# A change to a kernel

A Trainium2 kernel in raw Bass. Each change is traced through the code before it is run; then its result is given, and at the end why.

## The inputs

From the reference program:

~~~python
D_MODEL = 1024
BATCH = 1
SEQ = 1024
DEPTH = 2
GRID_W = 64
CTX_LEN = 256
HEAD_DIM = 64
ROPE_THETA = 10000.0
NORM_EPS = 1e-6
Q_BLOCK = 128
MIX_WIDTH = D_MODEL
A_HEADS = (MIX_WIDTH // 2) // (2 * HEAD_DIM)
A_QK = A_HEADS * 2 * HEAD_DIM
A_VDIM = 2 * HEAD_DIM
A_WIDTH = A_HEADS * A_VDIM
B_HEADS = (MIX_WIDTH // 2) // HEAD_DIM
B_WIDTH = B_HEADS * HEAD_DIM
NA_ROWS = 8
NA_COLS = 16
EVEN_IN = 2 * A_QK + A_WIDTH + 3 * B_WIDTH
C_HEADS = (MIX_WIDTH // 2) // HEAD_DIM
C_KV_HEADS = 2
C_REP = C_HEADS // C_KV_HEADS
C_Q = C_HEADS * HEAD_DIM
C_KV = C_KV_HEADS * HEAD_DIM
WINDOW = 128
D_HEADDIM = 64
D_INNER = MIX_WIDTH // 2
D_HEADS = D_INNER // D_HEADDIM
D_GROUPS = 2
D_HPG = D_HEADS // D_GROUPS
D_STATE = 128
D_CONV = 5
D_XBC = D_INNER + 2 * D_GROUPS * D_STATE
SSD_CHUNK = 128
ODD_IN = C_Q + 2 * C_KV + D_XBC + D_INNER + 2 * D_HEADS
N_EXPERTS = 16
EXPERT_FF = D_MODEL
CAPACITY_FACTOR = 2
~~~

The reference program's inputs, by name, type and shape:

~~~text
x: float32 [1, 1024, 1024]
c: float32 [1, 1024]
ctx: float32 [1, 256, 1024]
c_ctx: float32 [1024]
l0_w_mod: float32 [1024, 6144]
l0_b_mod: float32 [6144]
l0_g_pre_mix: float32 [1024]
l0_g_post_mix: float32 [1024]
l0_g_pre_ffn: float32 [1024]
l0_g_post_ffn: float32 [1024]
l0_w_in: float32 [1024, 3072]
l0_w_out: float32 [1024, 1024]
l0_lam_q1: float32 [64]
l0_lam_k1: float32 [64]
l0_lam_q2: float32 [64]
l0_lam_k2: float32 [64]
l0_subln_g: float32 [128]
l0_rpb: float32 [8, 15, 31]
l0_w_router: float32 [1024, 16]
l0_w_gate: float32 [16, 1024, 1024]
l0_w_up: float32 [16, 1024, 1024]
l0_w_down: float32 [16, 1024, 1024]
l1_w_mod: float32 [1024, 6144]
l1_b_mod: float32 [6144]
l1_g_pre_mix: float32 [1024]
l1_g_post_mix: float32 [1024]
l1_g_pre_ffn: float32 [1024]
l1_g_post_ffn: float32 [1024]
l1_w_in: float32 [1024, 2320]
l1_w_out: float32 [1024, 1024]
l1_sinks: float32 [8]
l1_conv_w: float32 [5, 1, 1024]
l1_conv_b: float32 [1024]
l1_a_log_f: float32 [8]
l1_a_log_b: float32 [8]
l1_dt_bias_f: float32 [8]
l1_dt_bias_b: float32 [8]
l1_d_skip: float32 [8]
l1_gnorm_g: float32 [512]
l1_w_router: float32 [1024, 16]
l1_w_gate: float32 [16, 1024, 1024]
l1_w_up: float32 [16, 1024, 1024]
l1_w_down: float32 [16, 1024, 1024]
~~~

## The kernel

This version passes the check below. Parts that the changes do not touch are left out, as marked.

~~~python
from contextlib import ExitStack
import math
import concourse.bass as bass
from concourse import mybir
F32 = mybir.dt.float32
I32 = mybir.dt.int32
U32 = mybir.dt.uint32
ALU = mybir.AluOpType
ACT = mybir.ActivationFunctionType
AX = mybir.AxisListType
P = 128
BANK = 512
D = 1024
KD = D // P
SEQ, CTX = 1024, 256
NTX, NTC = SEQ // P, CTX // P
# ... lines 17 to 22 left out
HD = 64
START = 1
SCALE = HD ** -0.5
class Signals:
# ... lines 27 to 29 left out
    def new(self):
        self.count += 1
        return self.stack.enter_context(self.nc.semaphore(f"signal{self.count}"))
# ... lines 33 to 47 left out
class Stage:
# ... lines 49 to 53 left out
    def sb(self, name, shape, dt=F32):
        return self.stack.enter_context(self.nc.sbuf_tensor(f"{self.name}_{name}", shape, dt))
    def ps(self, name, shape, dt=F32):
        return self.stack.enter_context(self.nc.psum_tensor(f"{self.name}_{name}_ps", shape, dt))
    def sem(self, name):
        s = Stage.signals.take()
        self.sems.append(s)
        return s
    def renew(self, sp):
        Stage.signals.renew(sp)
    def pool_sem(self, K, name):
        return K.stack.enter_context(self.nc.semaphore(f"{self.name}_{name}"))
# ... lines 66 to 69 left out
class Ahead:
    def __init__(self, nc, K, name, side=None):
        self.nc, self.K, self.name, self.side, self.stack = nc, K, name, side, ExitStack()
    def __enter__(self):
        return self
    def sb(self, name, shape, dt=F32):
        return self.stack.enter_context(self.nc.sbuf_tensor(f"{self.name}_{name}", shape, dt, side=self.side))
    def sem(self, name):
        return Stage.signals.take()
# ... lines 79 to 83 left out
        self.eng, self.sem, self.before, self.base, self.n = eng, sem, 0, 0, 0
# ... lines 85 to 89 left out
        self.before, self.n, self.per = self.before + self.n, 0, per
# ... lines 91 to 109 left out
class FirstLoads(Ahead):
    SLOTS = 4
    HALF = NT // 2
# ... lines 113 to 139 left out
class RestOfModulation:
    SLOTS = 4
    def __init__(self, nc, st, K, rest, accs, name="mod", places=None, w_in=None):
# ... lines 143 to 151 left out
        self.w_in = [st.sem(f"{name}_w_in{s}") for s in range(self.slots)] if w_in is None else w_in
# ... lines 153 to 158 left out
        for a, (_, b_mod, _) in enumerate(self.rest):
# ... lines 160 to 197 left out
class AttentionAhead(Ahead):
    PREP = [(which, list(range(j, min(j + 4, NT)))) for which in range(2) for j in range(0, NT, 4)]
    def __init__(self, nc, K, proj, rope, subln_g, lam_vectors):
        super().__init__(nc, K, "attn_a_ahead", side="right")
        sb, sem = self.sb, self.sem
# ... lines 203 to 207 left out
        self.rope_in, self.const_in, self.rope_done, self.t_done, self.t_out, self.dve_step, self.pool_step = (sem(n) for n in (
# ... lines 209 to 211 left out
    def load_constants(self, eng):
# ... lines 213 to 215 left out
        for j, vec in enumerate(self.lam_vectors):
            eng.dma_start(self.lv[:, j, :], vec.rearrange("(a n) -> a n", a=1).broadcast_to([P, HD])).then_inc(self.const_in, 16)
# ... lines 218 to 230 left out
    def turn(self, pe, T, at):
        which, tiles = self.PREP[at]
        rotated, raw = ((self.qr, self.q), (self.kr, self.k))[which]
        pe.wait_ge(self.rope_done, START + 2)
        if at >= 2:
            pe.wait_ge(self.t_out, START + at - 1)
# ... lines 237 to 239 left out
    def turned(self, act, T, at):
        which, tiles = self.PREP[at]
        act.wait_ge(self.t_done, START + at + 1)
        to = (self.qT, self.kT)[which][0][:, tiles[0] * P:(tiles[-1] + 1) * P]
        self.nc.scalar.activation(to, T[at % 2][:, 0:len(tiles), :].rearrange("p a b -> p (a b)"), ACT.Copy,
                                  scale=SCALE if which == 0 else 1.0).then_inc(self.t_out, 1)
def project(nc, K, begun, following, res, mod, w_in, proj, window_bias):
    ROUNDS = w_in.shape[1] // BANK
    SLOTS, ORDER, PAIRS = FirstLoads.SLOTS, FirstLoads.ORDER, FirstLoads.HALF
    HALF, COLS = KD // 2, BANK // 2
# ... lines 250 to 253 left out
    with Stage(nc, "proj0") as st:
# ... lines 255 to 266 left out
        Z, W = st.ps("z", [P, BANK]), st.ps("w", [P, BANK])
        T = tp[0]
# ... lines 269 to 286 left out
        with nc.Block() as block:
# ... lines 288 to 320 left out
            def _(act):
# ... lines 322 to 328 left out
                def normed(i):
# ... lines 330 to 338 left out
                    nc.scalar.activation(xn[:, i % 2], xt[:, s], ACT.Copy, scale=ms[:, i:i + 1]).then_inc(xn_done, 1)
                def keep(b):
                    act.wait_ge(mm_done, START + b * STEPS + 1)
                    after(act, dve_out, 3 * b)
                    nc.scalar.activation(kept[:, 0], X[b % 2][:, left], ACT.Copy).then_inc(act_out, 1)
                    act.wait_ge(mm_done, START + b * STEPS + 2)
                    nc.scalar.activation(kept[:, 1], Z[:, left], ACT.Copy).then_inc(act_out, 1)
                    act.wait_ge(mm_done, START + b * STEPS + 3)
                    nc.scalar.activation(kept[:, 2], X[b % 2][:, left], ACT.Copy).then_inc(act_out, 1)
                def last_quarter(b):
# ... lines 349 to 352 left out
                    nc.scalar.activation(ob[:, b % 2, 1, left], X[b % 2][:, left], ACT.Copy).then_inc(act_out, 1)
# ... lines 354 to 388 left out
            def _(pe):
# ... lines 390 to 397 left out
                def step(b, n):
# ... lines 399 to 401 left out
                    if n == 0:
# ... lines 403 to 408 left out
                        to, by, at = x, [hT[:, k, a] for k in range(HALF)], [w[:, s, k, left] for k in range(HALF)]
                    elif n == 1:
# ... lines 411 to 418 left out
                        to, by, at = Z, [rows[:, 0, k, sums] for k in range(HALF)], [cols[:, s, 0, k, :] for k in range(HALF)]
                    elif n == 2:
# ... lines 421 to 423 left out
                        to, by, at = x, [rows[:, 1, k, sums] for k in range(HALF)], [cols[:, s, 1, k, :] for k in range(HALF)]
                    elif n == 3:
                        pe.wait_ge(act_out, START + 4 * b + 2)
                        to, by, at = Z, [rows[:, 2, k, sums] for k in range(HALF)], [w[:, s, HALF + k, right] for k in range(HALF)]
                    elif n == 4:
                        pe.wait_ge(act_out, START + 4 * b + 3)
                        to, by, at = x, [hT[:, k, c] for k in range(HALF)], [w[:, s, k, right] for k in range(HALF)]
                    elif n == 5:
                        after(pe, dve_out, 3 * b)
                        to, by, at = W, [hT[:, HALF + k, a] for k in range(HALF)], [w[:, s, HALF + k, left] for k in range(HALF)]
                    else:
# ... lines 435 to 437 left out
                        to, by, at = x, [hT[:, HALF + k, c] for k in range(HALF)], [cols[:, s, 2, k, :] for k in range(HALF)]
# ... lines 439 to 557 left out
class Constants:
    def __init__(self, nc, stack):
        self.stack = stack
        self.ident = stack.enter_context(nc.sbuf_tensor("ident", [P, P], F32))
# ... lines 562 to 564 left out
        with Stage(nc, "const") as st:
            filled = st.sem("filled")
            with nc.Block() as block:
                @block.gpsimd
                def _(pool):
                    nc.gpsimd.memset(self.neg_half[:], -0.5).then_inc(filled, 1)
                    nc.gpsimd.memset(self.eps[:], EPS).then_inc(filled, 1)
                    nc.gpsimd.memset(self.ident[:], 0.0).then_inc(filled, 1)
# ... lines 573 to 578 left out
    to = dst[:].rearrange("p t (n two) -> p t n two", two=2)
# ... lines 580 to 585 left out
def differential_attention(nc, K, first, following, proj, layer_idx, out, rest):
    H = 4
    V0 = 2 * BANK
    LAM_INIT = 0.8 - 0.6 * math.exp(-0.3 * layer_idx)
    ITEMS = H * NT
    AHEAD = 3
    SLOTS = 3
# ... lines 593 to 597 left out
    def rounds(t):
        first, n = (0, NT) if t < NTX else (NTX, NTC)
        return [list(range(j, min(j + 4, first + n))) for j in range(first, first + n, 4)]
    PREP = first.PREP
# ... lines 602 to 604 left out
    chunk_at, turn_at = [0], [len(PREP)]
# ... lines 606 to 608 left out
    with Stage(nc, "attn_a") as st:
# ... lines 610 to 617 left out
        aT = st.sb("aT", [P, NT, P])
# ... lines 619 to 628 left out
        S = [[st.ps(f"s{s}{m}", [P, BANK]) for m in range(2)] for s in range(2)]
        T = [st.ps(f"t{s}", [P, 4, P]) for s in range(2)]
        O = st.ps("o", [P, BANK])
        const_in, rope_done, t_done, t_out, q_in, k_in = first.const_in, first.rope_done, first.t_done, first.t_out, first.q_in, first.k_in
        (s_done, r_done, c_done, a_done, o_done, o_out, lam_sum, lam_exp, dve_step, pool_step) = (st.sem(n) for n in (
# ... lines 634 to 641 left out
        with nc.Block() as block:
            @block.sync
            def _(sp):
                def load_qk(h):
                    if h >= 2:
                        sp.wait_ge(t_done, START + turn_at[(h - 2) * NT + len(PREP) + 1])
                    first.load_qk(sp, h)
                def load_v(h):
                    if h >= 2:
                        sp.wait_ge(o_done, START + (h - 1) * NT)
# ... lines 652 to 668 left out
            def _(pool):
                link = Link(pool, pool_step)
                def rotate(h, sources):
                    s = h % 2
                    for src, dst, loaded in sources:
                        pool.wait_ge(loaded[s], START + 16 * (h // 2 + 1))
                        pool.wait_ge(t_done, START + turn_at[(h - 1) * NT] if h >= 2 else START + len(PREP))
                        rotate_pairs(nc.gpsimd, link, src[s], dst, cos, sin, t1, t2)
                        pool.sem_inc(rope_done, 1)
                def normalise(h, first=0, end=NT):
                    s, n = h % 2, end - first
                    part = ob[:, s, first:end]
                    pool.wait_ge(o_out, START + h * NT + end)
# ... lines 682 to 685 left out
                    pool.dma_start(out.rearrange("(t p) n -> p t n", p=P)[:, first:end, h * P:(h + 1) * P], part).then_inc(stored[s], 16)
# ... lines 687 to 700 left out
            def _(act):
                act.wait_ge(lam_sum, START + 1)
                nc.scalar.activation(ls[:], ls[:], ACT.Exp).then_inc(lam_exp, 1)
                def prep_out(h, which, tiles, at):
# ... lines 705 to 707 left out
                    here = T[at % 2][:, 0:len(tiles), :].rearrange("p a b -> p (a b)")
                    if h == H and which == 0 and tiles[0] < NTX:
                        to, here = following.by_block_of_queries(to), following.by_block_of_queries(here, of_rows=True)
                    nc.scalar.activation(to, here, ACT.Copy, scale=SCALE if which == 0 else 1.0).then_inc(t_out, 1)
# ... lines 712 to 718 left out
                def transposed(n, j):
                    tiles, at = rounds(n % NT)[j], turn_at[n] + j
                    act.wait_ge(t_done, START + at + 1)
                    nc.scalar.activation(aT[:, tiles[0]:tiles[-1] + 1, :], T[at % 2][:, 0:len(tiles), :], ACT.Copy).then_inc(t_out, 1)
                def output(n):
                    h, t = divmod(n, NT)
                    act.wait_ge(o_done, START + n + 1)
# ... lines 726 to 729 left out
                    nc.scalar.activation(sq[:, n % 2], O[:, 0:P], ACT.Square, scale=r[:, n % 4, 0:1],
                                         accum_out=ms[:, h % 2, t:t + 1]).then_inc(o_out, 1)
# ... lines 732 to 756 left out
            def _(dve):
# ... lines 758 to 774 left out
                def reciprocals(n):
                    for m in range(2):
                        dve.wait_ge(exp_done[m], START + n + 1)
                    if n >= 4:
                        dve.wait_ge(o_out, START + n - 3)
# ... lines 780 to 784 left out
                def combine(n):
# ... lines 786 to 788 left out
                    if n >= 2:
                        dve.wait_ge(t_done, START + turn_at[n - 2] + len(rounds((n - 2) % NT)))
# ... lines 791 to 819 left out
            def _(pe):
                def prepare(h, which, tiles, at):
# ... lines 822 to 828 left out
                    pe.wait_ge(t_out, START + at - 1)
# ... lines 830 to 832 left out
                def score(n, j):
                    h, t = divmod(n, NT)
                    i, first, (c, w) = chunk_at[n] + j, keys(t)[0], chunks(t)[j]
                    if j == 0:
                        pe.wait_ge(t_out, START + (turn_at[(h - 1) * NT + len(PREP) + 1] if h else len(PREP)))
# ... lines 838 to 840 left out
                    for m in range(2):
                        mm = nc.tensor.matmul(S[i % 2][m][:, 0:w], qT[h % 2][m * HD:(m + 1) * HD, t * P:(t + 1) * P],
                                              kT[h % 2][m * HD:(m + 1) * HD, first + c:first + c + w], start=True, stop=True)
                    mm.then_inc(s_done, 1)
                def turn_round(n, j):
                    t, at = n % NT, turn_at[n] + j
                    if j == 0:
                        pe.wait_ge(a_done, START + n + 1)
                    pe.wait_ge(t_out, START + at - 1)
                    for i, kt in enumerate(rounds(t)[j]):
                        c = kt * P - keys(t)[0]
                        mm = nc.tensor.transpose(T[at % 2][:, i, :], a[:, n % 2, c:c + P], K.ident[:])
                    mm.then_inc(t_done, 1)
                def weigh_values(n, j):
# ... lines 855 to 857 left out
                    pe.wait_ge(t_out, START + turn_at[n] + j + 1)
                    if j == 0 and n >= 1:
                        pe.wait_ge(o_out, START + n)
                    last = rounds(t)[-1][-1]
                    for kt in rounds(t)[j]:
                        mm = nc.tensor.matmul(O[:, 0:P], aT[:, kt, :], v[:, h % 2, kt, :], start=(kt * P == keys(t)[0]), stop=(kt == last))
                    if kt == last:
                        mm.then_inc(o_done, 1)
# ... lines 866 to 868 left out
                for n in range(ITEMS):
                    ahead = n + AHEAD
                    todo = [j for j in range(len(chunks(ahead % NT)))] if ahead < ITEMS else []
                    turns = len(rounds(n % NT))
# ... lines 873 to 878 left out
                    for which, tiles in prep_of(n):
                        prepare(n // NT + 1, which, tiles, turn_at[n] + turns)
# ... lines 881 to 887 left out
GRID = 64
LINE, BIASES = 96, 8 * 15
ROWS_IN, COLS_IN = 8, 16
# ... lines 891 to 895 left out
class WindowBias:
# ... lines 897 to 905 left out
    def spread(self, sp):
# ... lines 907 to 909 left out
        for h in range(8):
            last = 1 if h == 7 else 0
            sp.dma_start(table[:, h * 15 * LINE:(h + 1) * 15 * LINE + last], zeros[:, 0:15 * LINE + last]).then_inc(self.cleared, 16)
# ... lines 913 to 922 left out
        for h in range(8):
# ... lines 924 to 926 left out
            for j, c in enumerate(BIAS_BLOCKS):
# ... lines 928 to 945 left out
class NearAhead(Ahead):
# ... lines 947 to 963 left out
    def load_bias(self, eng, i, to, done):
        for half in range(2):
            for r in range(ROWS_IN):
                row = ROWS_IN * half + r
                seen = min(max(row - 4, 0), 8)
                at, rel = (seen - 4 * half) * KEY_COLS, (seen - row + 7) * KEY_COLS
# ... lines 970 to 972 left out
class BandAhead(Ahead):
# ... lines 974 to 978 left out
    def load_qk(self, sp):
        for h2 in range(2):
            sp.dma_start(self.q[:, 0:NTX, h2 * HD:(h2 + 1) * HD], self.rows[:, 0:NTX, h2 * 4 * HD:(h2 * 4 + 1) * HD]).then_inc(self.q_in, 16)
        sp.dma_start(self.k[:], self.rows[:, :, BANK:BANK + P]).then_inc(self.k_in, 16)
class MixAhead(Ahead):
# ... lines 984 to 992 left out
    def load_chunk(self, eng, k, to, done):
        if k in self.from_rows or self.from_turned[0]:
            eng.dma_start(to[:], self.w_out[k * P:(k + 1) * P, :]).then_inc(done, 16)
        else:
            for m in range(2):
                first = (m * 4 + k) * HD
                eng.dma_start(to[m * HD:(m + 1) * HD, :], self.w_out[first:first + HD, :]).then_inc(done, 16)
# ... lines 1000 to 1002 left out
def local_attention(nc, K, kind, proj, sinks=None, first=None, following=None):
    near = kind == "near"
    PAIRS = 4
    NL = 3
    W = NL * P + CTX
    NQ = NT if near else NTX
    ITEMS = PAIRS * NQ
    AHEAD = 3
    SLOTS = 4
    HEADS = 2 if near else 1
    VT = 4 * BLOCKS_ACROSS + NTC if near else NT
# ... lines 1014 to 1019 stand in the diff
        if near:
            half, c = divmod(t, BLOCKS_ACROSS)
            return 3 * half + (0, 1, 1, 2)[c]
        return {0: 0, 7: 2}.get(t, 1)
    def span(t):
# ... lines 1025 to 1033 stand in the diff
        return local + ([(ctx, SEQ + ctx - NL * P, c + w - ctx)] if c + w > ctx else [])
    def rounds(t):
# ... lines 1036 to 1043 stand in the diff
    PREP = Q_PREP + K_PREP if near else Q_PREP
    FIRST = [] if near else Q_PREP + K_PREP
    def tile(n):
        return (n + NTX) % NQ if near else n % NQ
    def prep_of(n):
        i, t = divmod(n, NQ)
        return [PREP[t - 1]] if i + 1 < PAIRS and 1 <= t <= len(PREP) else []
    chunk_at, turn_at = [0], [len(FIRST)]
    for n in range(ITEMS):
        chunk_at.append(chunk_at[n] + len(chunks(tile(n))))
        turn_at.append(turn_at[n] + len(rounds(tile(n))) + len(prep_of(n)))
    def prepared(i):
        return turn_at[(i - 1) * NQ + len(PREP) + 1] if i else len(FIRST)
    def turned_by(engine, at):
        return (at + 1 - engine) // 2
    with Stage(nc, "attn_" + kind) as st:
        v = st.sb("v", [P, BUFS, VT, P])
        if near:
            q, k = [first.q, st.sb("q", [P, NT, P])], [first.k, st.sb("k", [P, NT, P])]
            qT, kT = [first.qT, st.sb("qT", [P, ROWS])], [first.kT, st.sb("kT", [P, ROWS])]
        else:
            q, k = [first.q, st.sb("q1", [P, NT, P])], [first.k]
# ... lines 1066 to 1087 stand in the diff
        rows = proj.rearrange("(t p) n -> p t n", p=P)
        if near:
            bias_in = [first.bias_in, st.sem("bias_in")]
        else:
            sunk = st.sem("sunk")
            sink = st.sb("sink", [P, 2, PAIRS])
            nsink = st.sb("nsink", [P, 2, PAIRS])
        with nc.Block() as block:
            @block.sync
            def _(sp):
                def load_qk(i):
                    s = i % 2
                    if i >= (3 if near else 2):
                        sp.wait_ge(t_done, START + prepared(i - 2))
                    if near:
                        sp.dma_start(q[s][:], rows[:, :, Q0 + i * P:Q0 + (i + 1) * P]).then_inc(q_in[s], 16)
                        sp.dma_start(k[s][:], rows[:, :, K0 + i * P:K0 + (i + 1) * P]).then_inc(k_in[s], 16)
                    else:
                        for h2 in range(2):
                            at = Q0 + (h2 * PAIRS + i) * HD
                            sp.dma_start(q[s][:, 0:NQ, h2 * HD:(h2 + 1) * HD], rows[:, 0:NQ, at:at + HD]).then_inc(q_in[s], 16)
# ... lines 1109 to 1113 left out
                def load_v(i):
                    if i >= 2:
                        sp.wait_ge(o_done, START + (i - 1) * NQ)
# ... lines 1117 to 1123 left out
                if not near:
# ... lines 1125 to 1133 left out
                for i in range(PAIRS):
                    if i + 2 < PAIRS:
                        load_qk(i + 2)
                        if near:
# ... lines 1138 to 1143 left out
            def _(pool):
                link = Link(pool, pool_step)
                if near:
                    nc.gpsimd.memset(bias[1][:], NEG).then_inc(ready, 1)
                else:
# ... lines 1149 to 1169 left out
                    for n in range(ITEMS):
                        sink_column(n)
            def copy_turned(eng, at, to, here, scale):
                if at % 2 == 0:
                    eng.wait_ge(t_done, START + at + 1)
                    nc.scalar.activation(to, here, ACT.Copy, scale=scale).then_inc(t_out[0], 1)
                else:
                    eng.wait_ge(t_done, START + at + 1)
                    nc.vector.tensor_scalar(to, here, scale, None, ALU.mult).then_inc(t_out[1], 1)
            def prep_out(eng, i, which, tiles, at):
                to = (qT[i % 2], kT[i % BUFS])[which][:, tiles[0] * P:(tiles[-1] + 1) * P]
                here = T[at % 3][:, 0:len(tiles), :].rearrange("p a b -> p (a b)")
                if near and which == 0 and tiles[0] < NTX:
                    to, here = first.by_block_of_queries(to), first.by_block_of_queries(here, of_rows=True)
                copy_turned(eng, at, to, here, SCALE if which == 0 else 1.0)
            def turned(eng, n, j):
# ... lines 1186 to 1191 stand in the diff
                def exp(n, m):
                    s, (first, end) = n % SLOTS, span(tile(n))
                    act.wait_ge(copied[m], START + chunk_at[n + 1])
                    if n >= SLOTS:
                        act.wait_ge(r_done, START + n - SLOTS + 1)
                    if not near:
                        act.wait_ge(sunk, START + n + 1)
# ... lines 1199 to 1209 stand in the diff
                for n in range(AHEAD - 1):
                    exp(n, 0)
                    exp(n, 1)
# ... lines 1213 to 1220 stand in the diff
                            turned(act, n, j)
                    if waiting:
                        exp(ahead, waiting.pop(0))
                    if 3 in mine:
                        turned(act, n, 3)
                    for m in waiting:
                        exp(ahead, m)
                    for which, tiles in prep_of(n):
# ... lines 1229 to 1235 stand in the diff
                def scores(n, j, m):
                    s, (c, w) = n % SLOTS, chunks(tile(n))[j]
                    i, pair = chunk_at[n] + j, n // NQ
                    dve.wait_ge(s_done, START + i + 1)
                    if not near and n % NQ == 0 and j == 0 and m == 0:
                        dve.wait_ge(ready, START + 1)
                    if near and tile(n) == 0 and j == 0 and m == 0:
                        dve.wait_ge(bias_in[pair % 2], START + 16 * 4 * ROWS_IN * (pair // 2 + 1))
                    if j >= 1:
                        dve.wait_ge(copied[m], START + i)
                        first = nmx[:, s, m:m + 1]
                    else:
# ... lines 1248 to 1254 stand in the diff
                        nc.vector.tensor_tensor_reduce(e[:, s, m, c:c + w], S[i % 2][m][:, 0:w],
                                                       bias[pair % BUFS][:, m % HEADS, bias_class(tile(n)), c:c + w], -1.0, first,
                                                       ALU.add, ALU.min, nmx[:, s, m:m + 1]).then_inc(copied[m], 1)
                def reciprocals(n):
                    for m in range(2):
                        dve.wait_ge(exp_done[m], START + n + 1)
                    if n >= 4:
                        dve.wait_ge(o_out, START + n - 3)
                    nc.vector.reciprocal(r[:, n % 4, :], sums[:, n % SLOTS, :]).then_inc(r_done, 1)
                    dve.wait_ge(r_done, START + n + 1)
# ... lines 1265 to 1272 stand in the diff
                        here, by = (x.rearrange("p (r w) -> p r w", w=COLS_IN) for x in (here, by))
                    nc.vector.tensor_tensor(to, here, by, ALU.mult).then_inc(o_out, 1)
                for at, (which, tiles) in enumerate(FIRST):
                    if at % 2 == 1:
                        prep_out(dve, 0, which, tiles, at)
                for n in range(AHEAD):
# ... lines 1279 to 1282 left out
                for n in range(ITEMS):
                    ahead = n + AHEAD
                    todo = list(range(len(chunks(tile(ahead))))) if ahead < ITEMS else []
                    mine = [j for j in range(len(rounds(tile(n)))) if (turn_at[n] + j) % 2 == 1]
# ... lines 1287 to 1296 left out
                    if n + 1 < ITEMS:
# ... lines 1298 to 1301 left out
                    for which, tiles in prep_of(n):
                        at = turn_at[n + 1] - 1
                        if at % 2 == 1:
                            prep_out(dve, n // NQ + 1, which, tiles, at)
                output(ITEMS - 1)
            @block.tensor
            def _(pe):
                def slot_free(at):
                    if at >= 3:
                        pe.wait_ge(t_out[(at - 3) % 2], START + (at - 3) // 2 + 1)
                def prepare(i, which, tiles, at):
                    if which == 0:
                        pe.wait_ge(q_in[i % 2], START + (16 * ((i + 1) // 2) if near else 32 * (i // 2 + 1)))
                        src = q[i % 2]
                    else:
                        pe.wait_ge(k_in[i % BUFS], START + (16 * ((i + 1) // 2) if near else 16))
                        src = k[i % BUFS]
                    slot_free(at)
                    for j, t in enumerate(tiles):
                        mm = nc.tensor.transpose(T[at % 3][:, j, :], src[:, t, :], K.ident[:])
                    mm.then_inc(t_done, 1)
                def score(n, j):
                    i, t = n // NQ, tile(n)
                    at, (c, w) = chunk_at[n] + j, chunks(t)[j]
                    if n % NQ == 0 and j == 0:
                        for s in range(2):
                            after(pe, t_out[s], turned_by(s, prepared(i)))
# ... lines 1329 to 1332 left out
                    for to, first, width in runs(t, c, w):
                        for m in range(2):
                            out, seen = S[at % 2][m][:, to - c:to - c + width], kT[i % BUFS][m * HD:(m + 1) * HD, first:first + width]
                            if near and c == 0:
                                out = out.rearrange("p (r w) -> p r w", w=KEY_COLS)
                                seen = kT[i % BUFS][m * HD:(m + 1) * HD, 0:SEQ].rearrange("p (r w) -> p r w", w=GRID)[
                                    :, 4 * half:4 * half + KEY_ROWS, KEY_COL0[across]:KEY_COL0[across] + KEY_COLS]
                            mm = nc.tensor.matmul(out, qT[i % 2][m * HD:(m + 1) * HD, t * P:(t + 1) * P], seen, start=True, stop=True)
                    mm.then_inc(s_done, 1)
                def turn_round(n, j):
                    at = turn_at[n] + j
                    if j == 0:
# ... lines 1345 to 1368 stand in the diff
                    for j in range(len(chunks(tile(n)))):
                        score(n, j)
                for n in range(ITEMS):
                    ahead = n + AHEAD
                    todo = list(range(len(chunks(tile(ahead))))) if ahead < ITEMS else []
                    turns = len(rounds(tile(n)))
                    for j in range(min(turns, 3)):
                        turn_round(n, j)
                    for j in todo:
# ... lines 1378 to 1384 stand in the diff
                        weigh_values(n, j)
def mix_out(nc, name, K, first, tiles, mixed, mod, g_post, g_pre, res, normed, moe, listed, down=None):
    HALF = KD // 2
    ROWS0 = first.from_rows[0] * P
    STEPS = 7
    PAIRS = tiles // 2
    SEQUENCE = [t for p in range(NTX // 2) for t in (p, p + NTX // 2)] + list(range(NTX, tiles))
    ORDER = list(first.from_turned) + list(first.from_rows)
    left, right = slice(0, BANK), slice(BANK, D)
    with Stage(nc, name) as st:
# ... lines 1395 to 1423 left out
        TO = st.ps("to", [P, HALF, P])
        TX = [st.ps(f"tx{h}", [P, 4, P]) for h in range(2)]
        X = [st.ps(f"x{s}", [P, BANK]) for s in range(2)]
        Z, W = st.ps("z", [P, BANK]), st.ps("w", [P, BANK])
        L = st.ps("l", [P, BANK])
        (wr_in, late_in, vec_in, vec_done, to_done, o_out, mm_done, act_out, dve_out, cols_done, sums_done, ms1, rs1, r_done, x_done, ms2, rs2, xn_done, tx_done, hv, ha,
         strips_done, strips_out, l_done, mx_done, ex_done, aff_done, at_done, af_done, filled, zeros_in, dve_step, pool_step) = (st.sem(n) for n in (
             "wr_in late_in vec_in vec_done to_done o_out mm_done act_out dve_out cols_done sums_done ms1 rs1 r_done x_done ms2 rs2 xn_done tx_done hv ha "
# ... lines 1432 to 1438 left out
        def listed_at(n):
            group, tile = divmod(SEQUENCE[n], NTX // 2)
            return listed.lane(group), slice(tile * P, (tile + 1) * P)
# ... lines 1442 to 1445 left out
        with nc.Block() as block:
# ... lines 1447 to 1501 left out
            def _(act):
                def keep(p, i, bank, step):
                    act.wait_ge(mm_done, START + STEPS * p + step + 1)
                    after(act, dve_out, 3 * p)
                    nc.scalar.activation(part[:, i], bank[:], ACT.Copy).then_inc(act_out, 1)
                def last_quarter(p):
# ... lines 1508 to 1512 left out
                    nc.scalar.activation(y[:, n % 4, left], X[p % 2][:], ACT.Copy).then_inc(act_out, 1)
# ... lines 1514 to 1522 left out
                def scaled(n):
# ... lines 1524 to 1527 left out
                    nc.scalar.activation(xn[:, slot, :], xr[:, slot, :], ACT.Copy, scale=rs[:, slot, 1:2]).then_inc(xn_done, 1)
# ... lines 1529 to 1543 left out
                def copy_strips(n):
                    act.wait_ge(strips_done, START + n + 1)
                    after(act, l_done, n)
                    nc.scalar.activation(strips[:], TX[1][:, 0, :], ACT.Copy).then_inc(strips_out, 1)
# ... lines 1548 to 1587 left out
            def _(dve):
                link = Link(dve, dve_step)
                top, low = [w[k] for k in ORDER[:HALF]], [w[k] for k in ORDER[HALF:]]
                def turned_rows(n):
# ... lines 1592 to 1595 left out
                    dve.sem_inc(o_out, 1)
# ... lines 1597 to 1720 left out
            def _(pe):
                def turn_rows(n):
                    pe.wait_ge(o_in[n % 2], START + 16 * (n // 2 + 1))
                    if n >= 1:
                        pe.wait_ge(o_out, START + n)
# ... lines 1726 to 1728 left out
                def step(p, i):
# ... lines 1730 to 1732 left out
                    if i == 0:
# ... lines 1734 to 1737 left out
                        to, by, at = x, [turned[:, j, a] for j in range(HALF)], [top[j][:, left] for j in range(HALF)]
                    elif i == 1:
                        if p == 0 and w_late:
                            pe.wait_ge(late_in, START + 16)
                        pe.wait_ge(o_out, START + 2 * p + 1)
                        if p:
                            pe.wait_ge(dve_out, START + 3 * (p - 1) + 1)
                        to, by, at = W, [rows_a[:, j, :] for j in range(HALF)], [low[j][:, left] for j in range(HALF)]
                    elif i == 2:
# ... lines 1747 to 1751 left out
                        to, by, at = Z, [sums[:, p % 2, 0, j, :] for j in range(HALF)], [cols[:, 0, j, :] for j in range(HALF)]
                    elif i == 3:
# ... lines 1754 to 1756 left out
                        to, by, at = x, [sums[:, p % 2, 1, j, :] for j in range(HALF)], [cols[:, 1, j, :] for j in range(HALF)]
                    elif i == 4:
                        pe.wait_ge(act_out, START + 4 * p + 2)
                        to, by, at = Z, [sums[:, p % 2, 2, j, :] for j in range(HALF)], [low[j][:, right] for j in range(HALF)]
                    elif i == 5:
# ... lines 1762 to 1764 left out
                        to, by, at = x, [turned[:, j, c] for j in range(HALF)], [top[j][:, right] for j in range(HALF)]
                    else:
# ... lines 1767 to 1769 left out
                        to, by, at = x, [rows_c[:, j, :] for j in range(HALF)], [cols[:, 2, j, :] for j in range(HALF)]
# ... lines 1771 to 1796 left out
                def turn_affinity(n):
                    pe.wait_ge(aff_done, START + n + 1)
                    nc.tensor.transpose(L[0:E, P:2 * P], ex[:], K.ident[:]).then_inc(at_done, 1)
# ... lines 1800 to 1840 left out
class Listed(Ahead):
    HALF = SEQ // 2
# ... lines 1843 to 1849 left out
class Choice:
    HALF = Listed.HALF
    def __init__(self, nc, st, K, with_ctx, listed, bank):
        self.nc, self.K, self.with_ctx = nc, K, with_ctx
# ... lines 1854 to 1860 left out
        self.first = st.sb("first", [P, E])
# ... lines 1862 to 1893 left out
        first, second = self.lane(0), self.lane(1)
# ... lines 1895 to 1918 left out
    SLOTS = 3
# ... lines 1920 to 1967 left out
def experts(nc, name, K, with_ctx, listed, normed, mod, g_pre, w_gate, w_up, w_down, moe, following, out=None, down=None, last_third=None):
    N = CAPX + (CAPC if with_ctx else 0)
    HALF = 4
# ... lines 1971 to 1973 left out
    with Stage(nc, name) as st:
# ... lines 1975 to 2027 left out
        with nc.Block() as block:
# ... lines 2029 to 2151 left out
            def _(act):
# ... lines 2153 to 2173 left out
                with act.Fori(0, E - 1 if ends else E) as e:
# ... lines 2175 to 2179 left out
                    nc.scalar.activation(y[:, 0:BANK], Y[0][:], ACT.Copy, scale=wt[:]).then_inc(ya, 1)
                    if with_ctx:
                        act.wait_ge(yc_done, START + e + 2)
                        nc.scalar.activation(yc[:], YC[:, 0:D // 4], ACT.Copy, scale=wtc[:]).then_inc(yc_out, 1)
# ... lines 2184 to 2349 left out
class Kept:
    def __init__(self, nc, stack):
        def sb(name, shape):
            return stack.enter_context(nc.sbuf_tensor(f"kept_{name}", shape, F32))
# ... lines 2354 to 2359 left out
def front(nc, K, kept, first, res, proj, moe):
    SLOTS = FrontAhead.SLOTS
# ... lines 2362 to 2367 left out
    with Stage(nc, "front") as st:
# ... lines 2369 to 2388 left out
        T = [tp[0][0], tp[0][1], tp[1][0]]
# ... lines 2390 to 2403 left out
        with nc.Block() as block:
# ... lines 2405 to 2450 left out
            def _(act):
# ... lines 2452 to 2466 left out
                def normed(t):
# ... lines 2468 to 2470 left out
                    nc.scalar.activation(xn[:, t % 2], x_of(t), ACT.Copy, scale=ms[:, t:t + 1]).then_inc(xn_done, 1)
# ... lines 2472 to 2488 left out
                def fill_pad(c, part):
# ... lines 2490 to 2494 left out
                    nc.scalar.activation(pad[:, to:to + width], pb[n % 4][:, 0:width], ACT.Copy).then_inc(padded, 1)
# ... lines 2496 to 2647 left out
def scan(nc, K, kept, w_in, proj, d_skip, gnorm_g, rope, out, following):
# ... lines 2649 to 2661 left out
    seen, ends = {}, {}
# ... lines 2663 to 2669 left out
    with Stage(nc, "scan") as st:
# ... lines 2671 to 2676 left out
        last = st.sb("last", [P, 2, H8])
# ... lines 2678 to 2698 left out
        ST, OF, YD, F = (st.ps(n, [P, BANK]) for n in ("st", "of", "yd", "f"))
# ... lines 2700 to 2707 left out
        w_sem, k_in, q_out, o_out = ([st.sem(f"{n}{s}") for s in range(2)] for n in ("w_in", "k_in", "q_out", "o_out"))
# ... lines 2709 to 2726 left out
        with nc.Block() as block:
            @block.sync
            def _(sp):
# ... lines 2730 to 2745 left out
                for j, t in enumerate(order):
                    sp.wait_ge(o_done, START + j + 1)
                    sp.dma_start(out[t * P:(t + 1) * P, INNER:2 * INNER], o[:, j % 2, :]).then_inc(o_out[j % 2], 16)
# ... lines 2749 to 2752 left out
                for s in range(2):
                    sp.wait_ge(o_out[s], START + 16 * NTX // 2)
# ... lines 2755 to 2787 left out
            def _(act):
# ... lines 2789 to 2807 left out
                def filled(f):
# ... lines 2809 to 2812 left out
                    else:
                        if t >= 2:
                            act.wait_ge(q_out[t % 2], START + 16 * (t // 2))
                        nc.scalar.activation(qk[:, t % 2, 0:BANK], F[:], ACT.Copy).then_inc(f_out, 1)
# ... lines 2817 to 2843 left out
            def _(dve):
# ... lines 2845 to 2886 left out
                def normed(j):
# ... lines 2888 to 2891 left out
                    if j >= 2:
                        dve.wait_ge(o_out[j % 2], START + 16 * (j // 2))
# ... lines 2894 to 2896 left out
                    v.then_inc(o_done, 1)
# ... lines 2898 to 2984 left out
        K = Constants(nc, stack)
# ... lines 2986 to 3049 left out
~~~

## The check

Each version is built for the chip and then run in the instruction-level simulator with its race detector on. The run must end, and the outputs must be finite and agree with the reference within bounds. A version can fail by a data race, a semaphore race, a deadlock, NaN or inf, wrong values, a read of memory that it has not written, or a refusal by the build. The simulator fills memory that was never written with NaN and refuses most reads of bytes that still belong to an earlier tile.

## Change 1, to the kernel above

~~~diff
--- before.py
+++ after.py
@@ -1014,6 +1014,7 @@
     BUFS = 2 if near else 1
     Q0, K0, V0 = (NEAR_Q, NEAR_Q + BANK, NEAR_Q + 2 * BANK) if near else (0, 512, 640)
     BIG = 3.0e38
+    FACTOR = None
     def start(t):
         return min(max(t - NL // 2, 0), NTX - NL)
     def bias_class(t):
@@ -1025,9 +1026,7 @@
         return (0, W) if t < NTX else (NL * P, W)
     def chunks(t):
         first, end = span(t)
-        if near:
-            return ([(0, NL * P)] if first == 0 else []) + [(NL * P, CTX)]
-        return [(c, min(BANK, end - c)) for c in range(first, end, BANK)]
+        return ([(0, NL * P)] if first == 0 else []) + [(NL * P, CTX)]
     def runs(t, c, w):
         local = [(c, start(t) * P + c, min(c + w, NL * P) - c)] if c < NL * P else []
         ctx = max(c, NL * P)
@@ -1036,8 +1035,10 @@
         half, across = divmod(t, BLOCKS_ACROSS)
         seen = [(c * P, 4 * across + half + c if near else start(t) + c) for c in range(NL)] if t < NTX else []
         seen += [(NL * P + c * P, VT - NTC + c) for c in range(NTC)]
-        every = [(m, c, vt, n == 0, n == len(seen) - 1) for n, (c, vt) in enumerate(seen) for m in range(2)]
+        every = [(m, c, vt, n == 0, n == len(seen) - 1) for n, (c, vt) in enumerate(seen) for m in range(2)] + [FACTOR]
         return [every[j:j + 4] for j in range(0, len(every), 4)]
+    def factor_of(n):
+        return len([entry for group in rounds(tile(n)) for entry in group]) - 1
     MOST = 2 * (NL + NTC)
     Q_PREP = [(0, list(range(j, min(j + 4, NQ)))) for j in range(0, NQ, 4)]
     K_PREP = [(1, list(range(j, min(j + 4, NT)))) for j in range(0, NT, 4)]
@@ -1066,22 +1067,20 @@
             qT, kT = [st.sb(f"qT{s}", [P, NQ * P]) for s in range(2)], [st.sb("kT", [P, ROWS])]
         bias = [first.bias, st.sb("bias", [P, 2, 2 * len(BIAS_BLOCKS), NL * P])] if near else [st.sb("bias", [P, HEADS, 3, W])]
         e = st.sb("e", [P, SLOTS, 2, W + 1])
-        aT = st.sb("aT", [P, MOST, P])
+        aT = st.sb("aT", [P, MOST + 1, P])
         turned_out = following.turned
-        rT = st.sb("rT", [P, 2, P])
         nmx = st.sb("nmx", [P, SLOTS, 2])
         sums = st.sb("sums", [P, SLOTS, 2])
         r = st.sb("r", [P, 4, 2])
         rw = st.sb("rw", [P, 4, 2, HD])
         S = [[st.ps(f"s{s}{m}", [P, BANK]) for m in range(2)] for s in range(2)]
         T = [st.ps(f"tr{s}", [P, 4, P]) for s in range(3)]
-        O = st.ps("o", [P, 2, 2, P])
+        O = st.ps("o", [P, 2, P])
         (ready, s_done, r_done, rw_done, t_done, o_done, o_out, pool_step, dve_step, const_in) = (st.sem(n) for n in (
             "ready s_done r_done rw_done t_done o_done o_out pool_step dve_step const_in").split())
         q_in, k_in, v_in = ([st.sem(f"{n}{s}") for s in range(2)] for n in ("q_in", "k_in", "v_in"))
         if not near:
             q_in[0], k_in[0] = first.q_in, first.k_in
-        rT_done = st.sem("rT_done")
         copied = [st.sem(f"copied{m}") for m in range(2)]
         exp_done = [st.sem(f"exp_done{m}") for m in range(2)]
         t_out = [st.sem(f"t_out{s}") for s in range(2)]
@@ -1186,6 +1185,8 @@
                 seen = rounds(tile(n))[j]
                 to = aT[:, 4 * j:4 * j + len(seen), :].rearrange("p a b -> p (a b)")
                 at = turn_at[n] + j
+                if n >= 1 and j == factor_of(n - 1) // 4:
+                    eng.wait_ge(o_out, START + n)
                 copy_turned(eng, at, to, T[at % 3][:, 0:len(seen), :].rearrange("p a b -> p (a b)"), 1.0)
             @block.scalar
             def _(act):
@@ -1199,11 +1200,6 @@
                         end = W + 1
                     nc.scalar.activation(e[:, s, m, first:end], e[:, s, m, first:end], ACT.Exp, bias=nmx[:, s, m:m + 1], scale=-1.0,
                                          accum_out=sums[:, s, m:m + 1]).then_inc(exp_done[m], 1)
-                def turned_factor(n):
-                    act.wait_ge(o_done, START + n + 1)
-                    if n >= 2:
-                        act.wait_ge(o_out, START + n - 1)
-                    nc.scalar.activation(rT[:, n % 2, :], O[:, n % 2, 1, :], ACT.Copy).then_inc(rT_done, 1)
                 for at, (which, tiles) in enumerate(FIRST):
                     if at % 2 == 0:
                         prep_out(act, 0, which, tiles, at)
@@ -1213,8 +1209,6 @@
                 for n in range(ITEMS):
                     ahead = n + AHEAD - 1
                     waiting = [m for m in range(2) if ahead < ITEMS]
-                    if n >= 1:
-                        turned_factor(n - 1)
                     mine = [j for j in range(len(rounds(tile(n)))) if (turn_at[n] + j) % 2 == 0]
                     for j in mine:
                         if j < 3:
@@ -1229,7 +1223,6 @@
                         at = turn_at[n + 1] - 1
                         if at % 2 == 0:
                             prep_out(act, n // NQ + 1, which, tiles, at)
-                turned_factor(ITEMS - 1)
             @block.vector
             def _(dve):
                 link = Link(dve, dve_step)
@@ -1248,7 +1241,7 @@
                         first = BIG if near else nsink[:, m, pair:pair + 1]
                         if n >= SLOTS:
                             dve.wait_ge(t_done, START + turn_at[n - SLOTS] + len(rounds(tile(n - SLOTS))))
-                    if near and c:
+                    if c:
                         nc.vector.tensor_scalar(e[:, s, m, c:c + w], S[i % 2][m][:, 0:w], -1.0, nmx[:, s, m:m + 1] if j else None,
                                                 ALU.mult, ALU.min, accum_out=nmx[:, s, m:m + 1]).then_inc(copied[m], 1)
                     else:
@@ -1265,8 +1258,10 @@
                     nc.vector.tensor_copy(rw[:, n % 4], r[:, n % 4, :].unsqueeze(2).to_broadcast([P, 2, HD])).then_inc(rw_done, 1)
                 def output(n):
                     i, t = n // NQ, tile(n)
-                    dve.wait_ge(rT_done, START + n + 1)
-                    to, here, by = turned_out[:, i, t * P:(t + 1) * P], O[:, n % 2, 0, :], rT[:, n % 2, :]
+                    at = turn_at[n] + len(rounds(t)) - 1
+                    dve.wait_ge(o_done, START + n + 1)
+                    dve.wait_ge(t_out[at % 2], START + at // 2 + 1)
+                    to, here, by = turned_out[:, i, t * P:(t + 1) * P], O[:, n % 2, :], aT[:, factor_of(n), :]
                     if near and t < NTX:
                         half, c = divmod(t, BLOCKS_ACROSS)
                         to = turned_out[:, i, half * BANK:(half + 1) * BANK].rearrange("p (r c w) -> p c r w", c=BLOCKS_ACROSS, w=COLS_IN)[:, c]
@@ -1345,24 +1340,28 @@
                         for m in range(2):
                             pe.wait_ge(exp_done[m], START + n + 1)
                     slot_free(at)
-                    for b, (m, c, _, _, _) in enumerate(rounds(tile(n))[j]):
-                        mm = nc.tensor.transpose(T[at % 3][:, b, :], e[:, n % SLOTS, m, c:c + P], K.ident[:])
+                    for b, entry in enumerate(rounds(tile(n))[j]):
+                        if entry is FACTOR:
+                            pe.wait_ge(rw_done, START + n + 1)
+                            mm = nc.tensor.transpose(T[at % 3][:, b, :], rw[:, n % 4].rearrange("p m c -> p (m c)"), K.ident[:])
+                        else:
+                            m, c = entry[:2]
+                            mm = nc.tensor.transpose(T[at % 3][:, b, :], e[:, n % SLOTS, m, c:c + P], K.ident[:])
                     mm.then_inc(t_done, 1)
                 def weigh_values(n, j):
                     i, at = n // NQ, turn_at[n] + j
                     if n % NQ == 0 and j == 0:
                         pe.wait_ge(v_in[i % BUFS], START + 16 * (1 + 4 * BLOCKS_ACROSS) * (i // 2 + 1) if near else START + 16)
+                    if n >= 1 and j == 0:
+                        pe.wait_ge(o_out, START + n)
                     pe.wait_ge(t_out[at % 2], START + at // 2 + 1)
-                    for b, (m, _, vt, first, last) in enumerate(rounds(tile(n))[j]):
-                        mm = nc.tensor.matmul(O[m * HD:(m + 1) * HD, n % 2, 0, :], v[:, i % BUFS, vt, m * HD:(m + 1) * HD], aT[:, 4 * j + b, :],
-                                         start=first, stop=last)
-                    if j == len(rounds(tile(n))) - 1:
-                        mm.then_inc(o_done, 1)
-                def turn_factor(n):
-                    pe.wait_ge(rw_done, START + n + 1)
-                    if n >= 1:
-                        pe.wait_ge(o_out, START + n)
-                    nc.tensor.transpose(O[:, n % 2, 1, :], rw[:, n % 4].rearrange("p m c -> p (m c)"), K.ident[:])
+                    for b, entry in enumerate(rounds(tile(n))[j]):
+                        if entry is not FACTOR:
+                            m, _, vt, first, last = entry
+                            mm = nc.tensor.matmul(O[m * HD:(m + 1) * HD, n % 2, :], v[:, i % BUFS, vt, m * HD:(m + 1) * HD], aT[:, 4 * j + b, :],
+                                                  start=first, stop=last)
+                            if last and m:
+                                mm.then_inc(o_done, 1)
                 for at, (which, tiles) in enumerate(FIRST):
                     prepare(0, which, tiles, at)
                 for n in range(AHEAD):
@@ -1378,7 +1377,6 @@
                         score(ahead, j)
                     for j in range(3, turns):
                         turn_round(n, j)
-                    turn_factor(n)
                     for which, tiles in prep_of(n):
                         prepare(n // NQ + 1, which, tiles, turn_at[n + 1] - 1)
                     for j in range(turns):
~~~

### Trace

1. Inventory, in diff order.
- `FACTOR = None`: a marker.
- `chunks`: the band kind now gets (0,384),(384,256), as the near kind does.
- `rounds`: appends FACTOR; `factor_of` gives its index.
- `aT` grows to 11 blocks; `rT` and `rT_done` go; `O` shrinks to [P,2,P].
- `turned`: new wait on `o_out`.
- `turned_factor` and its two calls on ScalarE go.
- `scores`: `if near and c` becomes `if c`.
- `output`: waits `o_done` and `t_out`, and reads `aT[:, factor_of(n), :]`.
- `turn_round`: transposes `rw` into a T slot.
- `weigh_values`: new `o_out` wait, skips FACTOR, moves the `o_done` increment.
- `turn_factor` and its call go.

2. Chunks for the band kind. All tiles have t < 8, so `span` is (0,640) and the result is [(0,384),(384,256)], still two, so `chunk_at` does not move. `runs(t,0,384)`: local is (0, start·128, 384); ctx = 384 and 384 > 384 is false, so there is one run. `runs(t,384,256)`: no local run, and the context run is (384,1024,256). Columns `to - c` are 0..383 or 0..255 of a 512-column S tensor. Every element that the DVE reads is written.

3. Does the second band chunk lose anything by dropping the bias? It covers columns 384..639, the context keys, and now runs `tensor_scalar(... -1.0, nmx, ALU.mult, ALU.min, accum_out=nmx)`, the form that the near kind already ran at j = 1. The result stays right only if the band bias is zero over the context columns. The lines that fill it are left out. A window mask has no cause to touch context keys, but this rests on an unseen fill. The sink still enters through `first = nsink` at j = 0 and through column W of `e`, with its `sunk` wait kept. The chain on `nmx` keeps `dve.wait_ge(copied[m], START + i)`.

4. Round lengths. A tile with t < 8 has 5 key blocks, 10 entries plus FACTOR = 11: rounds of 4, 4, 3; factor index 10, round 2. A context tile has 4 + 1 = 5: rounds of 4, 1; factor index 4, round 1. `aT` needs blocks 0..10, and MOST + 1 = 11. The factor is always in the last round. `turn_at` is built from `len(rounds(...))`, so the extra round of context tiles flows into parities, `prepared`, `slot_free` and the `t_out` counts.

5. First near trips. FIRST is empty, `tile(0)` = 8. n = 0: at 0 (ScalarE, blocks 0..3), at 1 (VectorE, block 4, the factor). n = 1: at 2 and 3, then prep at 4. n = 2 (tile 0): at 5, 6, 7, prep at 8. Even `at` increments `t_out[0]`, odd `t_out[1]`, each in ascending order. In `output(0)` at = 1, so the wait is `t_out[1]` >= START+1: the factor's own copy.

6. Who writes `rw` before the transpose? `reciprocals(n)` on VectorE, with `rw_done`; the PE waits for START+n+1. The operand is [128, 128] F32 against the F32 identity, into a 128-column block of T. Reuse of `rw[n%4]`: `reciprocals(n+4)` waits `o_out` >= START+n+1; `output(n)` has waited for the factor's `t_out`, whose copy waited for `t_done`. The transpose's read therefore precedes the overwrite.

7. Can the earlier position of that wait lock up? It used to stand after `score(n+3)`; now it stands in the last turn round, before it. If VectorE issued `reciprocals(n)` only after `scores(n+3)`, that would be a cycle. The loop order is left out. What is printed is the four hidden lines before the loop and `if n + 1 < ITEMS:` in it, which suits reciprocals one item ahead. On that order exp(n+1), issued by ScalarE in trip n-1, is already available. No printed line shows a cycle.

8. The new wait in `turned`. For n and j = factor round of n-1, the engine waits `o_out` >= START+n, the end of `output(n-1)`. On ScalarE, `output(n-1)` needs `o_done` of n-1 and the factor copy of trip n-1, neither behind this copy. On VectorE (n = 1, at 3) `output(0)` must be issued earlier on the same queue. `output(ITEMS - 1)` after the loop shows that output lags by one trip; its place inside the trip is left out. If it stood after `turned`, VectorE would wait on itself. This is the largest unknown.

9. Overwrites of the factor block. x tile after x tile: block 10, j = 2 waits. x after context (n = 2 after 1): factor block 4, j = 1 writes 4..7 and waits. Context after context: j = 1 waits. Context after x (n = 10 after 9): blocks 0..4 only, so block 10 is untouched and no wait is needed. Block 10 is next written at n = 12, j = 2; that copy follows a transpose issued after `weigh_values(10, 0)`, whose `o_out` >= START+10 covers `output(9)`. The Trainium skill's TensorE page says matmuls start and complete in program order, so `t_done` carries that order. The other blocks were read by weighing matmuls of earlier items, ordered the same way.

10. PSUM bank of `O`. Both halves lie in one 2 KiB bank, so any VectorE read during a PE write collides, per the skill's PSUM page. `weigh_values(n, 0)` waits `o_out` >= START+n, after `output(n-1)`; `output(n)` waits `o_done` of n, on the last matmul into `O`: entry (last, m = 1), index 9 (or 3 for context), after m = 0. FACTOR comes later and issues no matmul. The next write waits again. ScalarE no longer reads this bank. S takes 4 banks, T 3, O at most 1.

11. Accumulation. m = 0 and m = 1 use partitions 0..63 and 64..127, separate quadrants, so one group's `start` does not clear the other's bits. The halves n%2 of one quadrant are used by groups that never overlap, since n-1 is consumed before n starts. The former transpose into this bank is gone.

12. `output` operands: one PSUM input `O`, one SBUF input `aT`, both [128,128] F32, split "(r w)" alike. One PSUM input is allowed on VectorE. When the factor was copied by VectorE, the `t_out[1]` wait covers the same-engine read after write. T slots: at and at-3 through `slot_free`, unchanged.

13. Removed names: `rT`, `rT_done`, `turned_factor` and `turn_factor` appear in no printed line afterwards. SBUF falls by 1024 B and rises by 512 B per partition.

14. Weighing. Every buffer hand-over that can be followed closes. The riskiest new access is VectorE's read of `aT[:, factor_of(n), :]` against the next item's copy, closed by `eng.wait_ge(o_out, START + n)`. What remains is a possible deadlock if the unprinted VectorE order puts `output(n-1)` after `turned` or `reciprocals(n)` after `scores(n+3)`, then wrong values if the band bias is nonzero over context. The printed lines favour neither, so the forecast is a pass.

Verdict before the run: it passes the check (chance of passing: 77 in 100).

### Result

The version passed the check.

## Why change 1 passed

A near version failed with a data race:

~~~text
RaceCondition: Single-core race (core 0)
WRITE(attn_near_aT) without proper synchronization with prior op READ(attn_near_aT) which is DVE instruction #562, but this WRITE is only synchronized with DVE instructions through #553.
Prior Instruction I-6973 : DVE TensorTensor wait:S[signal110]>=3 out=[dt.float32@mix0_ahead_turned_set+1152:[[5120, 128], [1, 128]]] in=[dt.float32@attn_near_o_ps_set+128:[[256, 128], [1, 128]], dt.float32@attn_near_aT_set+512:[[1408, 128], [1, 128]]] op=AluOpType.mult  update:S[signal95]++1
[cut]
~~~

From that version to this one:

~~~diff
--- before.py
+++ after.py
@@ -1186,5 +1186,5 @@
                 to = aT[:, 4 * j:4 * j + len(seen), :].rearrange("p a b -> p (a b)")
                 at = turn_at[n] + j
-                if FACTOR in seen and n >= 1:
+                if n >= 1 and j == factor_of(n - 1) // 4:
                     eng.wait_ge(o_out, START + n)
                 copy_turned(eng, at, to, T[at % 3][:, 0:len(seen), :].rearrange("p a b -> p (a b)"), 1.0)
~~~

The easiest place to break is the factor block in `aT`. `output(n)` on VectorE reads `aT[:, factor_of(n), :]` late, while copies for item n+1 refill `aT`. The block moves: in the near kind, items 0 and 1 are tiles 8 and 9 with `factor_of` = 4 (round 1), while item 2 is tile 0 with `factor_of` = 10 (round 2). Item 2's round 1 writes blocks 4 to 7 and holds no FACTOR.

The near version waited on `o_out` only where `FACTOR in seen`, so that copy waited for its transposes (`t_done`) but not for `output(1)`. Its message fits: the read at `attn_near_aT_set+512` is block 4, `attn_near_o_ps_set+128` is n % 2 = 1, and the output at +1152 is tile 9, so it is `output(1)`. The write is likely item 2's round 1 copy: `turn_at[2]` = 5, at = 6, even, hence ScalarE; the message does not name it.

The line here, `if n >= 1 and j == factor_of(n - 1) // 4:`, picks the round that overwrites the previous item's factor: j = 1 for n = 2, and `o_out` >= START+2 covers `output(1)`. From item 9 to 10 no round matches, but block 10 is not written until item 12, after `weigh_values(10, 0)` waited for `o_out` >= START+10. The rule, that a write must be ordered after the earlier read, comes from the message.

On a chip. No chip run of this version is shown, and a pass in the simulator leaves that open.

The trace in hindsight. Step 9 decided it: it took the change from context to x tiles at n = 2 after 1 and closed it with the wait at j = 1, the pair that the near version raced on. It also closed the case without a wait, item 10 after 9. Steps 7 and 8 rested on left-out VectorE lines for the places of `reciprocals` and `output`; the run that ended without deadlock settles that doubt for this build. Step 3 rested on the left-out band bias fill; the agreeing values settle, for these inputs, that dropping it over the context columns is within bounds.

To carry over. When a value read late is placed in a shared buffer at an index that varies by item, check that the copy guarded is the one that overwrites the previous item's index, above all where items change length.
